# A change to a kernel

A Trainium2 kernel in raw Bass. Each change is traced through the code before it is run; then its result is given, and at the end why.

## The inputs

From the reference program:

~~~python
D_MODEL = 1024
BATCH = 1
SEQ = 128
DEPTH = 2
DEC_BATCH = 1
DEC_SEQ = 1024
PAST_LEN = 128
GRID_W = 64
N_BRANCH = 3
NA_HEADS = 8
NA_HEAD_DIM = 64
NA_WIDTH = NA_HEADS * NA_HEAD_DIM
NA_WIN_ROWS = 8
NA_WIN_COLS = 16
FNET_GROUPS = 4
FNET_GROUP_DIM = 128
FNET_WIDTH = FNET_GROUPS * FNET_GROUP_DIM
DIFF_HEADS = 4
DIFF_QK_DIM = 64
DIFF_V_DIM = 2 * DIFF_QK_DIM
DIFF_WIDTH = DIFF_HEADS * DIFF_V_DIM
BRANCH_WIDTH = 512
IN_WIDTH = 4 * NA_WIDTH + 2 * FNET_WIDTH + 4 * DIFF_WIDTH + N_BRANCH * D_MODEL
ROPE_BASE = 10000.0
EPS = 1e-6
Q_BLOCK = 128
NEG_INF = -1e30
kernel_name = "hybrid_diffusion_na_fnet_diffattn_step"
F32 = jnp.float32
_drawn_inputs = setup_inputs
def setup_inputs(seed: int = 0) -> dict:
    key = jax.random.key(seed)
    ks = jax.random.split(key, 24)
    n = jax.random.normal
    D = D_MODEL
    return {
        "x_prompt": n(ks[0], (BATCH, SEQ, D), F32),
        "x_sample": n(ks[1], (DEC_BATCH, DEC_SEQ, D), F32),
        "cache_na_k": n(ks[2], (DEC_BATCH, DEPTH, NA_HEADS, PAST_LEN, NA_HEAD_DIM), F32),
        "cache_na_v": n(ks[3], (DEC_BATCH, DEPTH, NA_HEADS, PAST_LEN, NA_HEAD_DIM), F32),
        "cache_diff_k": n(ks[4], (DEC_BATCH, DEPTH, DIFF_HEADS, PAST_LEN, 2 * DIFF_QK_DIM), F32),
        "cache_diff_v": n(ks[5], (DEC_BATCH, DEPTH, DIFF_HEADS, PAST_LEN, DIFF_V_DIM), F32),
        "c": n(ks[6], (DEC_BATCH, D), F32),
        "c_ctx": n(ks[7], (D,), F32),
        "norm_g": 1.0 + 0.02 * n(ks[8], (DEPTH, D), F32),
        "w_mod": 0.5 * D ** -0.5 * n(ks[9], (DEPTH, D, 3 * D), F32),
        "b_mod": 0.01 * n(ks[10], (DEPTH, 3 * D), F32),
        "w_in": D ** -0.5 * n(ks[11], (DEPTH, D, IN_WIDTH), F32),
        "na_rpb": 0.1 * n(ks[12], (DEPTH, NA_HEADS, 2 * NA_WIN_ROWS - 1, 2 * NA_WIN_COLS - 1), F32),
        "fnet_w": FNET_WIDTH ** -0.5 * n(ks[13], (DEPTH, FNET_WIDTH, FNET_WIDTH), F32),
        "diff_lq1": 0.1 * n(ks[14], (DEPTH, DIFF_QK_DIM), F32),
        "diff_lk1": 0.1 * n(ks[15], (DEPTH, DIFF_QK_DIM), F32),
        "diff_lq2": 0.1 * n(ks[16], (DEPTH, DIFF_QK_DIM), F32),
        "diff_lk2": 0.1 * n(ks[17], (DEPTH, DIFF_QK_DIM), F32),
        "diff_subln_g": 1.0 + 0.02 * n(ks[18], (DEPTH, DIFF_V_DIM), F32),
        "w_branch": BRANCH_WIDTH ** -0.5 * n(ks[19], (DEPTH, N_BRANCH, BRANCH_WIDTH, D), F32),
        "w_out": D ** -0.5 * n(ks[20], (DEPTH, D, D), F32),
        "final_g": 1.0 + 0.02 * n(ks[21], (D,), F32),
    }
def setup_inputs(seed=0):
    import zlib
    import numpy as np
    out = dict(_drawn_inputs(seed))
    spreads = {}
    factors = {'cache_na_k': 6.031,
     'cache_na_v': 5.075,
     'cache_diff_k': 4.796,
     'cache_diff_v': 4.496,
     'norm_g': 2.93,
     'b_mod': 4.14,
     'na_rpb': 39.32,
     'diff_lq1': 4.379,
     'diff_lk1': 5.297,
     'diff_lq2': 4.386,
     'diff_lk2': 6.101,
     'diff_subln_g': 8.0,
     'final_g': 7.519}
    for name, (base, spread) in spreads.items():
        noise = np.random.default_rng([zlib.crc32(name.encode()), seed]).standard_normal(out[name].shape)
        drawn = base * np.exp(spread * noise) if base else spread * noise
        out[name] = jnp.asarray(drawn.astype(out[name].dtype))
    for name, factor in factors.items():
        out[name] = (out[name] * factor).astype(out[name].dtype)
    return out
~~~

## The kernel

This version passes the check below. Parts that the changes do not touch are left out, as marked.

~~~python
import math
from collections import namedtuple
import numpy as np
import concourse.bass as bass
from concourse import mybir
F32 = mybir.dt.float32
F32R = mybir.dt.float32r
ALU = mybir.AluOpType
ACT = mybir.ActivationFunctionType
AX = mybir.AxisListType
P = 128
DEPTH = 2
D = 1024
KT = D // P
TL = 1024
TC = 128
T = TL + TC
TILES = T // P
LT = TL // P
CH = 384
NC = T // CH
PAST = 128
# ... lines 23 to 25 left out
HEADS = 4
BW = 512
BK = BW // P
# ... lines 29 to 36 stand in the diff
    out = []
    for kind in kinds:
        if kind == "g":
            out.append(("g", l, "", at))
            at += 1
        else:
            out.append((kind, l, ph, p + 1))
    return out
def plan():
    out = []
    for l in range(DEPTH):
        for ph in ("na", "fn", "df"):
            if ph == "fn":
                out += [("u", l, ph, g) for g in range(HEADS)]
                out += [(r, l, ph, m) for m in range(HEADS) for r in "zw"]
                continue
# ... lines 53 to 71 stand in the diff
UNIT_JOBS = [c for c in SPLIT if in_units(c)]
UNIT_NO = {c: i for i, c in enumerate(UNIT_JOBS)}
PLAIN_NO = {c: i for i, c in enumerate(c for c in UNIT_JOBS if c[0] != "z")}
# ... lines 75 to 81 left out
        steps.append([units.pop(0) for _ in range(2 if t < more else 1)])
    return steps
GATES_NA = 11
# ... lines 85 to 90 left out
        steps.append([units.pop(0) for _ in range(2 if t in two else 1)])
# ... lines 92 to 108 left out
def unit_banks():
    banks, before = {}, {}
    for l in range(DEPTH):
        for ph in ("na", "df"):
# ... lines 113 to 126 left out
BANK, BEFORE = unit_banks()
def chunk_k(c):
    return BK if c[0] in "wb" else KT
GH = TL // GW
# ... lines 131 to 133 left out
BIAS_W = 10 * P
# ... lines 135 to 138 left out
def bias_at(t):
    if t == LT:
# ... lines 141 to 147 stand in the diff
    TILE_B = P * 4
    class Place:
        def __init__(self, at):
# ... lines 151 to 159 left out
    wraw = keep("wraw", [P, 2, KT, P])
    whi = keep("whi", [P, 2, KT, P], F32R)
    wlo = keep("wlo", [P, 2, KT, P], F32R)
    ident = keep("ident", [P, P])
    ones = keep("ones", [P, P])
    eps = keep("eps", [P, 1])
    csil = keep("csil", [P, KT, 2])
    gcol = keep("gcol", [P, DEPTH, KT])
    bcol = keep("bcol", [P, DEPTH, MODS])
    subg = keep("subg", [P, DEPTH])
    modr = keep("modr", [P, MODS, 2])
# ... lines 171 to 180 left out
    pl = Place(y0)
    ysum = pl("ysum", [P, KT, T])
# ... lines 183 to 190 left out
    pl = Place(y0)
    xtok = pl("xtok", [P, TILES, D])
    wmod0 = nc.alloc_sbuf_tensor_at("wmod0", [P, 4, KT, MOD_GROUP * P], F32, offset=base)
    pl = Place(y0)
# ... lines 195 to 200 left out
    qraw = pl("qraw", [P, T])
# ... lines 202 to 206 left out
    obuf = pl("obuf", [P, T])
    stat = pl("stat", [P, 2, 8])
# ... lines 209 to 215 stand in the diff
    assert pl.at <= nc.sbuf_usable_end, pl.at - nc.sbuf_usable_end
    pl = Place(na_at)
# ... lines 218 to 230 left out
    pl = Place(y0)
# ... lines 232 to 252 left out
    pl = Place(arena0 + KT * TB)
    pl.at += 3 * TB
    oraw = pl("oraw", [P, 2, T])
    gth = pl("gth", [P, 3, T])
    assert pl.at <= nc.sbuf_usable_end, pl.at - nc.sbuf_usable_end
    xold = nc.alloc_sbuf_tensor_at("xold", [P, 2, T], F32, offset=arena0 + KT * TB + 3 * TB)
    pl = Place(y0)
# ... lines 260 to 263 left out
    pl = Place(y0)
    lamraw = nc.alloc_sbuf_tensor_at("lamraw", [P, DEPTH, 4, 64], F32, offset=base + 4 * KT * MOD_GROUP * TILE_B)
    lammul = nc.alloc_sbuf_tensor_at("lammul", [P, DEPTH, 2, 64], F32, offset=base + 4 * KT * MOD_GROUP * TILE_B + DEPTH * 4 * 64 * 4)
    ps = nc.alloc_psum_tensor("ps", [P, 8, 512], F32)
    flat = ps[:].rearrange("p b n -> p (b n)")
    def group(g):
        return ps[:, 3 * g:3 * g + NC, 0:CH]
# ... lines 271 to 277 stand in the diff
        f_store u_pair pair_copied folded x_done q_done q_copied f_hi f_lo f_ctx
        sqo_ready sso_done sso_read rso_ready out_ready o_load0 o_load1 o_hi o_lo g_load0 g_load1 g_load2 y_added
        x_load0 x_load1 y_hi y_lo fin_tr fin_rs fin_y fin_st0 fin_st1""".split()
    S = namedtuple("Semaphores", names)(*[nc.alloc_semaphore(n) for n in names])
# ... lines 282 to 285 left out
    def barrier(eng):
        barriers[eng] = barriers.get(eng, 0) + 1
        eng.drain().then_inc(S.bar, 1)
        eng.wait_ge(S.bar, 5 * barriers[eng])
    evacs = {"act": S.act_evac, "dve": S.dve_evac}
    def evacuated(*c):
        who = ROUTE[c[0]]
        return evacs[who], sum(ROUTE[x[0]] == who for x in JOBS[:JOB_NO[c] + 1])
# ... lines 294 to 307 left out
    def loaded_no(n):
        return w_load[n % 2], 16 * (n // 2 + 1)
    with nc.Block() as block:
# ... lines 311 to 325 stand in the diff
                    issued[0] += 1
# ... lines 327 to 334 stand in the diff
                    return cols(w_branch[l, i // KT], i % KT)
                if kind == "o":
                    return cols(w_out[l], i)
# ... lines 338 to 342 left out
            def keep_streaming(c):
                weights_to(CHUNK[c] + 3)
                kind, l, ph, p = c
                if kind == "g":
                    sp.wait_ge(*unit_evac(c, NC - 1))
                    src = na_gates[p % 2] if p < GATES_NA else gst
                    sp.dma_start(gates_dram[p], src[:]).then_inc(S.g_store, 16)
                if kind in "kv":
                    out = {"na": (new_na_k, new_na_v), "df": (new_diff_k, new_diff_v)}[ph]["kv".index(kind)]
# ... lines 352 to 357 stand in the diff
                    sp.wait_ge(S.x_split, 2 * n)
# ... lines 359 to 362 left out
            for out, src in ((craw[:], cvec), (gcol[:], norm_g), (bcol[:], b_mod), (subg[:], subln_g)):
                sp.dma_start(out, src).then_inc(S.setup_load, 16)
# ... lines 365 to 368 left out
            for g in range(MODS // MOD_GROUP):
                if g >= 4:
                    sp.wait_ge(S.mod_used, MOD_GROUP * (g - 3))
                cols = slice(g * MOD_GROUP * P, (g + 1) * MOD_GROUP * P)
# ... lines 373 to 376 left out
            for l in range(DEPTH):
                sp.dma_start(xs_dram.rearrange("k p t -> p k t"), xT[:]).then_inc(S.store, 16)
                weights_to(CHUNK["q", l, "na", 0] + 2)
# ... lines 380 to 386 stand in the diff
                for p in range(HEADS):
                    n, u = 2 * HEADS * l + p, l * HEADS + p
                    weights_to(CHUNK["z", l, "na", p] + 3)
                    if p + 1 < HEADS:
                        cached(l, "na", p + 1, n + 1)
# ... lines 392 to 398 stand in the diff
                sp.wait_ge(S.g_store, 16 * (l * 3 * KT + GATES_NA))
# ... lines 400 to 402 left out
                for out, src in ((tab_c[:], dft_c), (tab_x[:], dft_x), (tab_t[:], dft_t)):
                    sp.dma_start(out, src).then_inc(S.tab_load, 16)
                for m in range(HEADS):
                    weights_to(CHUNK["w", l, "fn", m] + 4)
                    sp.wait_ge(*evacuated("w", l, "fn", m))
# ... lines 408 to 411 left out
                sp.dma_start(cosT[:], rope[0]).then_inc(S.rope_load, 16)
                sp.dma_start(sinT[:], rope[1]).then_inc(S.rope_load, 16)
# ... lines 414 to 432 left out
                def gate_load(i):
# ... lines 434 to 436 left out
                    sp.dma_start(gth[:, i % 3, :], gates_dram[i]).then_inc(g_load[n % 3], 16)
                def out_load(i):
                    if i >= 2:
                        sp.wait_ge(S.o_lo, l * 3 * BK + i - 1)
# ... lines 441 to 448 stand in the diff
                    weights_to(CHUNK["b", l, "", i] + 4)
# ... lines 450 to 457 left out
                for m in range(KT):
                    weights_to(CHUNK["o", l, "", m] + 3)
                    if m >= 2:
                        sp.wait_ge(*evacuated("o", l, "", m - 2))
                        sp.dma_start(xold[:, m % 2, :], xs_dram[m]).then_inc(x_load[m % 2], 16)
                barrier(sp)
            sp.dma_start(fg[:], final_g.rearrange("(o d) -> o d", o=1).broadcast_to([P, D])).then_inc(S.fg_load, 16)
# ... lines 465 to 471 left out
        def _(pe):
            mm = nc.tensor.matmul
# ... lines 474 to 502 left out
            def first_units(l):
                cs = [("q", l, "na", 0), ("k", l, "na", 0)]
# ... lines 505 to 532 left out
            for g in range(2 * TILES):
                t, half = divmod(g, 2)
                if g >= 2:
# ... lines 536 to 548 stand in the diff
                    pe.wait_ge(S.mrow_copied, g - 1)
                for k in range(KT):
                    x = mm(ps[0:2, 5 + g % 2, :], csil[:, k, :], wmod0[:, g % 4, k, :],
                           start=(k == 0), stop=(k == KT - 1))
                x.then_inc(S.mrow_done, 1)
            def modulation_columns(g):
                pe.wait_ge(S.mrow_copied, g + 1)
                for j in range(MOD_GROUP):
                    i = g * MOD_GROUP + j
                    nc.tensor.transpose(ps[:, 7, 2 * i:2 * i + 2], mrow[:, g % 2, j * P:(j + 1) * P], ident[0:2, 0:2]
                                        ).then_inc(S.mod_used, 1)
            def sum_squares(l):
                pe.wait_ge(S.sq_added, (KT - 1) * (l + 1))
                for n in range(NC):
                    x = mm(ps[:, n, 0:CH], ones[:], sqs[:, n * CH:(n + 1) * CH], start=True, stop=True)
                x.then_inc(S.ss_done, 1)
            pe.wait_ge(S.csil_ready, 1)
# ... lines 566 to 573 left out
            for l in range(DEPTH):
# ... lines 575 to 579 left out
                for p in range(HEADS):
# ... lines 581 to 602 left out
                    def values(t):
# ... lines 604 to 607 left out
                        for j, vtile in enumerate(tiles):
                            for a, b in ((vhi, pth), (vlo, pth), (vhi, ptl)):
# ... lines 610 to 615 stand in the diff
                    values_to_rows(n, v, 1, 4)
                    unit(z, 1)
# ... lines 618 to 624 left out
                    for t, units in enumerate(na_steps(l, p)):
                        probs_t(t, 0)
# ... lines 627 to 633 stand in the diff
                barrier(pe)
                job(("u", l, "fn", 0), hhi, hlo)
                pe.wait_ge(S.tab_load, 48 * (l + 1))
                for g in range(HEADS):
# ... lines 638 to 643 left out
                    pe.wait_ge(*evacuated("u", l, "fn", g))
# ... lines 645 to 678 left out
                for h in range(HEADS):
# ... lines 680 to 727 left out
                    for t, units in enumerate(steps[1:]):
# ... lines 729 to 745 left out
                        if t % 2 or t == LT:
                            if len(units) > 1:
                                pe.wait_ge(*unit_evac(*units[0]))
# ... lines 749 to 762 stand in the diff
            for t in range(TILES):
                if t >= 4:
# ... lines 765 to 769 left out
        def _(act):
            fn = nc.scalar.activation
            split = [0]
            def split_to(s_end):
                while split[0] < min(s_end, len(SPLIT)):
                    s = split[0]
                    n, kt = CHUNK[SPLIT[s]], chunk_k(SPLIT[s])
                    act.wait_ge(*loaded_no(n))
                    if s >= 2:
                        act.wait_ge(S.w_used, s - 1)
                    fn(whi[:, s % 2, 0:kt, :], wraw[:, n % 2, 0:kt, :], ACT.Copy).then_inc(S.w_hi, 1)
                    split[0] += 1
            def projected(*c):
                split_to(SPLIT_NO[c] + 2)
                act.wait_ge(S.w_used, SPLIT_NO[c] + 1)
                return group(JOB_NO[c] % 2)
            def evacuate(c, n):
                kind, l, ph, p = c
                src, cols = ps[:, BANK[c, n], 0:CH], slice(n * CH, (n + 1) * CH)
                act.wait_ge(*unit_done(c, n))
                if kind == "z":
                    to = df_zs[p % 2] if ph == "df" else zs
                    fn(to[:, cols], src, ACT.Tanh, scale=0.5).then_inc(S.z_tanh, 1)
                elif kind == "g":
                    if n == 0:
                        at = gate_no(c)
                        if p >= GATES_NA:
                            act.wait_ge(S.g_store, 16 * at)
                        elif p >= 2:
                            act.wait_ge(S.g_store, 16 * (at - 1))
# ... lines 800 to 806 stand in the diff
                    fn(kraw[:, cols], src, ACT.Copy).then_inc(S.u_evac, 1)
                else:
# ... lines 809 to 815 stand in the diff
                    act.wait_ge(S.x_split, 2 * pair_no(l, ph, p) - 1)
                if n == 0 and kind == "k":
                    act.wait_ge(S.x_split, 2 * pair_no(l, ph, p))
                if n == 0 and kind == "v":
                    act.wait_ge(S.v_done, 3 * pair_no(l, ph, p))
                if n == NC - 1 and kind in "kv":
                    act.wait_ge(S.k_store, 32 * pair_no(l, ph, p))
            def query_high():
                fn(qh[:], qraw[:], ACT.Copy).then_inc(S.x_hi, 1)
            def key_high(n):
                act.wait_ge(S.kc_load, 16 * (n + 1))
                fn(kh[:], kraw[:], ACT.Copy).then_inc(S.x_hi, 1)
            def cached_high(n):
                act.wait_ge(S.vc_load, 16 * (n + 1))
                fn(vhi[:, TILES, :], vraw[:], ACT.Copy).then_inc(S.vc_hi, 1)
# ... lines 831 to 857 left out
            for l in range(DEPTH):
# ... lines 859 to 861 left out
                for m in range(KT):
                    act.wait_ge(S.t_ready, l * KT + m + 1)
                    for j, (a, b) in enumerate(((0, TL), (TL, T))):
                        x = fn(hhi[:, m, a:b], tn[:, m % 2, a:b], ACT.Identity, bias=modr[:, m, j:j + 1])
                    x.then_inc(S.hi_ready, 1)
# ... lines 867 to 870 left out
                act.drain()
# ... lines 872 to 875 left out
                for p in range(HEADS):
                    n, u = 2 * HEADS * l + p, l * HEADS + p
                    u0 = u * 2 * TILES
                    z = ("z", l, "na", p)
# ... lines 880 to 886 stand in the diff
                        act.wait_ge(S.na_pt, u0 + 2 * t + e + 1)
# ... lines 888 to 904 left out
                    for t, units in enumerate(na_steps(l, p)):
                        highs(t, 0)
                        highs(t, 1)
# ... lines 908 to 913 stand in the diff
                            key_high(n + 1)
# ... lines 915 to 918 left out
                for g in range(HEADS):
# ... lines 920 to 923 left out
                    for gg in ((0, 1) if g == 0 else (g + 1,) if g + 1 < HEADS else ()):
# ... lines 925 to 928 left out
                        fn(uT[:, gg % 2, TL:], u_in[:, 2, TL - 2 * CH:], ACT.Copy).then_inc(S.act_evac, 1)
# ... lines 930 to 958 left out
                def head_norm(u):
                    for c in range(NC):
                        act.wait_ge(S.sso_done, NC * u + c + 1)
                        fn(rso[:, c * CH:(c + 1) * CH], ps[:, 3 + c, 0:CH], ACT.Ln, bias=eps[:, 0:1],
                           scale=1.0 / P).then_inc(S.sso_read, 1)
# ... lines 964 to 975 left out
                for h in range(HEADS):
# ... lines 977 to 980 left out
                    def exps(t, m):
                        nk = TC if t == LT else TL + PAST
# ... lines 983 to 988 left out
                        fn(out, flat[:, 1536 * m:1536 * m + nk], ACT.Exp,
                           bias=stat[:, t % 2, m:m + 1], accum_out=stat[:, t % 2, 2 + m:3 + m]).then_inc(S.df_e, 1)
# ... lines 991 to 1066 left out
        def _(dve):
# ... lines 1068 to 1073 left out
            v.tensor_reduce(lprod[:], lammul[:], AX.X, ALU.add).then_inc(S.lprod_ready, 1)
            dve.wait_ge(S.cth_ready, 2)
            v.scalar_tensor_tensor(out=cth[:], in0=cth[:], scalar=1.0, in1=craw[:], op0=ALU.add, op1=ALU.mult)
            v.tensor_tensor(neglam[:], lexp[:, :, 1], lexp[:, :, 0], ALU.subtract)
            dve.drain()
            v.tensor_scalar(csil[:], cth[:], 0.5, None, ALU.mult).then_inc(S.csil_ready, 1)
# ... lines 1080 to 1083 left out
            for g in range(2 * TILES):
                t, half = divmod(g, 2)
                dve.wait_ge(S.xtok_done, g + 1)
                v.tensor_copy(xT[:, 4 * half:4 * half + 4, t * P:(t + 1) * P],
                              ps[:, g % 2, :].rearrange("p (k n) -> p k n", k=4)).then_inc(S.xtok_used, 1)
            for g in range(MODS // MOD_GROUP):
                dve.wait_ge(S.mrow_done, g + 1)
                if g >= 2:
                    dve.wait_ge(S.mod_used, MOD_GROUP * (g - 1))
                v.tensor_copy(mrow[:, g % 2, :], ps[0:2, 5 + g % 2, :]
# ... lines 1094 to 1102 stand in the diff
                                           op0=ALU.add, op1=ALU.mult)
                v.tensor_scalar(mul_g[:], modr[:, 2 * KT:, :], 0.25, None, ALU.mult).then_inc(S.mod_ready, 1)
                dve.drain()
                dve.wait_ge(S.rstd_ready, l + 1)
                def scaled(m):
# ... lines 1108 to 1110 left out
                    x.then_inc(S.t_ready, 1)
                def h_low(m):
                    dve.wait_ge(S.hi_ready, l * KT + m + 1)
# ... lines 1114 to 1116 left out
                    x.then_inc(S.h_ready, 1)
                scaled(0)
                for m in range(KT):
                    if m + 1 < KT:
# ... lines 1121 to 1126 stand in the diff
                    dve.wait_ge(S.z_tanh, NC * ZGATE_NO[c] + n + 1)
                    v.scalar_tensor_tensor(out=to, in0=to, scalar=1.0, in1=ps[:, BANK[c, n], 0:CH],
                                           op0=ALU.add, op1=ALU.mult).then_inc(S.z_evac, 1)
                def value_low(n, i, bank):
                    a, b = 4 * i, min(4 * i + 4, TILES)
                    dve.wait_ge(S.v_hi, 3 * n + i + 1)
                    v.tensor_tensor(vlo[:, a:b, :], ps[:, bank, 0:(b - a) * P].rearrange("p (t n) -> p t n", n=P),
                                    vhi[:, a:b, :].bitcast(F32), ALU.subtract).then_inc(S.v_lo, 1)
                for p in range(HEADS):
# ... lines 1136 to 1138 left out
                    def biased(t, e):
                        nk, at = P * len(na_tiles(t)), bias_at(t)
                        dve.wait_ge(S.na_s, u0 + 2 * t + e + 1)
# ... lines 1142 to 1149 stand in the diff
                        dve.wait_ge(S.na_e, u0 + 2 * t + e + 1)
                        v.reciprocal(st[:, 4:5], st[:, 3:4])
                        dve.drain()
                        v.tensor_scalar(sn[:, e, 0:nk], sn[:, e, 0:nk], st[:, 4:5], None, ALU.mult
                                        ).then_inc(S.na_p, 1)
                    def lows(t, e):
                        n = len(na_tiles(t))
                        dve.wait_ge(S.na_pth, u0 + 2 * t + e + 1)
                        v.tensor_tensor(ptl[:, t % 2, 0:n, e, :], ps[:, 6 + e, 0:n * P].rearrange("p (t n) -> p t n", n=P),
                                        pth[:, t % 2, 0:n, e, :].bitcast(F32), ALU.subtract).then_inc(S.na_ptc, 1)
                    def gated(t):
# ... lines 1161 to 1163 left out
                        for e in range(2):
                            r = slice(64 * e, 64 * e + 64)
                            x = v.tensor_tensor(obuf[r, P * t:P * t + P], ps[r, 4, P * e:P * e + P],
                                                zs[r, P * t:P * t + P], ALU.mult)
                        x.then_inc(S.na_o, 1)
                    value_low(n, 0, 5)
# ... lines 1170 to 1176 stand in the diff
                    normed(0, 0)
                    normed(0, 1)
                    silu_unit(z, 2)
                    for t in range(TILES):
                        lows(t, 0)
                        lows(t, 1)
                        if t + 1 < TILES:
                            biased(t + 1, 0)
# ... lines 1185 to 1190 stand in the diff
                    n = l * HEADS + g
                    for j in range(5):
# ... lines 1193 to 1246 left out
                for h in range(HEADS):
# ... lines 1248 to 1250 left out
                    def maxes(t, m):
                        nk = TC if t == LT else TL + PAST
# ... lines 1253 to 1255 left out
                    def scaled_e2(t):
                        st = stat[:, t % 2]
                        nk = TC if t == LT else TL + PAST
# ... lines 1259 to 1262 left out
                    def combined(t):
                        st = stat[:, t % 2]
                        nk = TC if t == LT else TL + PAST
# ... lines 1266 to 1268 left out
                    def lows(t, g):
                        dve.wait_ge(S.df_pth, u * (3 * LT + 1) + 3 * t + g + 1)
                        w = min(4, TILES - 4 * g) if t < LT else 1
                        at = (slice(None), slice(4 * g, 4 * g + w), slice((t % 2) * P, (t % 2 + 1) * P))
# ... lines 1273 to 1316 left out
                def out_low(i):
                    dve.wait_ge(S.o_hi, l * 3 * BK + i + 1)
                    v.tensor_tensor(oml[i // BK][:, i % BK, :], oraw[:, i % 2, :],
                                    omh[i // BK][:, i % BK, :].bitcast(F32), ALU.subtract).then_inc(S.o_lo, 1)
# ... lines 1321 to 1326 left out
                for i in range(3 * KT):
# ... lines 1328 to 1330 left out
                    dve.wait_ge(S.w_used, SPLIT_NO["b", l, "", i] + 1)
                    out = ysum[:, m, :] if b == 0 else gth[:, i % 3, :]
# ... lines 1333 to 1338 stand in the diff
                        y_low(i - 2 * KT - 2)
                y_low(KT - 2)
                y_low(KT - 1)
                for m in range(KT):
                    n = l * KT + m
                    dve.wait_ge(S.w_used, SPLIT_NO["o", l, "", m] + 1)
# ... lines 1345 to 1353 left out
                    x.then_inc(S.dve_evac, 1)
                barrier(dve)
            dve.wait_ge(S.fg_load, 16)
# ... lines 1357 to 1364 left out
        def _(pool):
            g_ = nc.gpsimd
            split = [0]
            def split_to(s_end):
                while split[0] < min(s_end, len(SPLIT)):
                    s = split[0]
                    n, kt = CHUNK[SPLIT[s]], chunk_k(SPLIT[s])
                    pool.wait_ge(S.w_hi, s + 1)
                    g_.tensor_tensor(wlo[:, s % 2, 0:kt, :], wraw[:, n % 2, 0:kt, :],
                                     whi[:, s % 2, 0:kt, :].bitcast(F32), ALU.subtract).then_inc(S.w_lo, 1)
                    split[0] += 1
            def add_squares(i):
                for m in range(1, KT):
                    if m >= 2:
                        pool.drain()
                    pool.wait_ge(S.sq_ready, i * KT + m + 1)
                    g_.tensor_tensor(sqs[:], sqs[:], sq[:, m % 2, :], ALU.add).then_inc(S.sq_added, 1)
                    yield m
            g_.memset(ident[:], 0.0)
            pool.drain()
# ... lines 1385 to 1390 left out
            for l in range(DEPTH):
                def query_low(n):
                    pool.wait_ge(S.x_hi, 2 * n + 1)
                    g_.tensor_tensor(ql[:], qraw[:], qh[:].bitcast(F32), ALU.subtract).then_inc(S.x_split, 1)
                def key_low(n):
                    pool.wait_ge(S.x_hi, 2 * n + 2)
                    g_.tensor_tensor(kl[:], kraw[:], kh[:].bitcast(F32), ALU.subtract).then_inc(S.x_split, 1)
                def cached_low(n):
# ... lines 1399 to 1422 stand in the diff
                        key_low(n + 1)
                    split_to(SPLIT_NO[cs[-1]] + 3)
# ... lines 1425 to 1438 left out
                split_to(SPLIT_NO[fillers(l, "df", 0)[0]] + 1)
                key_low(n0)
                for h in range(HEADS):
# ... lines 1442 to 1459 stand in the diff
                    if l + 1 < DEPTH and m:
# ... lines 1461 to 1476 left out
def rope_tables():
    t = np.arange(TL)
    inv = (np.float32(10000.0) ** (-np.arange(0, 32, 2, dtype=np.float32) / np.float32(32))).astype(np.float32)
    d = np.arange(P) % 64
    where = np.where((d < 32)[:, None], (t % GH)[None], (t // GH)[None]).astype(np.float32)
    ang = where * inv[d % 16][:, None]
    sign = np.where(d % 32 < 16, -1.0, 1.0)[:, None]
# ... lines 1484 to 1490 stand in the diff
        tiles = na_tiles(t)[:-1]
        kc, kr = np.arange(len(tiles) * P)[None] // GH + GC * tiles[0], np.arange(len(tiles) * P)[None] % GH
        c = GC * t + qc
# ... lines 1494 to 1503 stand in the diff
    return y.reshape(1, GW, GH, D).transpose(0, 2, 1, 3).reshape(1, TL, D)
def heads_rows(a, of):
    return np.ascontiguousarray(a.reshape(1, DEPTH, HEADS * of, P // of, TC).transpose(0, 1, 2, 4, 3))
def kernel(x_prompt, x_sample, cache_na_k, cache_na_v, cache_diff_k, cache_diff_v, c, c_ctx, norm_g, w_mod, b_mod,
           w_in, na_rpb, fnet_w, diff_lq1, diff_lk1, diff_lq2, diff_lk2, diff_subln_g, w_branch, w_out, final_g):
# ... lines 1509 to 1515 stand in the diff
        "cache_na_v": arr(cache_na_v)[0].reshape(DEPTH, HEADS, 2, PAST, 64).transpose(0, 1, 3, 2, 4).reshape(DEPTH, HEADS, PAST, P),
        "cache_diff_k": arr(cache_diff_k)[0].transpose(0, 1, 3, 2), "cache_diff_v": arr(cache_diff_v)[0],
        "cvec": np.stack([arr(c)[0].reshape(KT, P).T, arr(c_ctx).reshape(KT, P).T], -1),
        "norm_g": arr(norm_g).reshape(DEPTH, KT, P).transpose(2, 0, 1),
        "w_mod": arr(w_mod), "b_mod": arr(b_mod).reshape(DEPTH, MODS, P).transpose(2, 0, 1), "w_in": arr(w_in),
# ... lines 1521 to 1527 stand in the diff
        "y_prompt": (1, TC, D), "y_sample": (1, TL, D), "new_na_k": (DEPTH, HEADS, P, TC),
        "new_na_v": (DEPTH, HEADS, P, TC), "new_diff_k": (DEPTH, HEADS, P, TC), "new_diff_v": (DEPTH, HEADS, P, TC),
    }
    nc = bacc.Bacc("TRN2", target_bir_lowering=False, num_devices=1)
    args = [nc.dram_tensor(n, a.shape, F32, kind="ExternalInput").ap() for n, a in ins.items()]
    args += [nc.dram_tensor(n, s, F32, kind="ExternalOutput").ap() for n, s in outs.items()]
    args.append(nc.dram_tensor("xs_dram", (KT, P, T), F32, kind="Internal").ap())
    args.append(nc.dram_tensor("outs_dram", (3, BK, P, T), F32, kind="Internal").ap())
    args.append(nc.dram_tensor("gates_dram", (3 * KT, P, T), F32, kind="Internal").ap())
# ... lines 1537 to 1542 left out
~~~

## The check

Each version is built for the chip and then run in the instruction-level simulator with its race detector on. The run must end, and the outputs must be finite and agree with the reference within bounds. A version can fail by a data race, a semaphore race, a deadlock, NaN or inf, wrong values, a read of memory that it has not written, or a refusal by the build. The simulator fills memory that was never written with NaN and refuses most reads of bytes that still belong to an earlier tile.

## Change 1, to the kernel above

~~~diff
--- before.py
+++ after.py
@@ -29,8 +29,8 @@
 EPS = 1e-6
 MODS = 3 * KT
 ROUTE = {"z": "dve", "u": "act", "w": "dve", "b": "dve", "o": "dve"}
-MOD_AHEAD = 6
 MOD_GROUP = 4
+MOD_STEPS = MODS // HEADS
 def fillers(l, ph, p):
     kinds = {"na": ("qkgvg", "qkgvg", "qkgvg", "ggggg"), "df": ("qgkgvg", "qkgvg", "qkgvg", "gggggg")}[ph][p]
     at = {"na": (0, 2, 4, 6), "df": (11, 14, 16, 18)}[ph][p]
@@ -53,19 +53,14 @@
             out += [(r, l, ph, 0) for r in "qkv"]
             for p in range(HEADS):
                 out += [("z", l, ph, p)] + fillers(l, ph, p)
-        if l + 1 < DEPTH:
-            out += [("m", l + 1, "", i) for i in range(MOD_AHEAD)]
-        for i in range(3 * KT):
-            out.append(("b", l, "", i))
-            if l + 1 < DEPTH and i + MOD_AHEAD < MODS:
-                out.append(("m", l + 1, "", i + MOD_AHEAD))
+        out += [("b", l, "", i) for i in range(3 * KT)]
         out += [("o", l, "", m) for m in range(KT)]
     return out
 def in_units(c):
     return c[0] in "qkvg" or (c[0] == "z" and c[2] != "fn")
 STREAM = plan()
 CHUNK = {c: i for i, c in enumerate(STREAM)}
-SPLIT = [c for c in STREAM if c[0] != "m"]
+SPLIT = STREAM
 SPLIT_NO = {c: i for i, c in enumerate(SPLIT)}
 JOBS = [c for c in SPLIT if not in_units(c)]
 JOB_NO = {c: i for i, c in enumerate(JOBS)}
@@ -141,7 +136,7 @@
         return BIAS_AT[0] + 2 * P
     return BIAS_AT[0 if t == 0 else 2 if t == LT - 1 else 1]
 def build(nc, x_prompt, x_sample, cache_na_k, cache_na_v, cache_diff_k, cache_diff_v, cvec, norm_g, w_mod,
-          b_mod, w_in, rpb, fnet_w, lams, subln_g, w_branch, w_out, final_g, na_mask, rope, dft_c, dft_x, dft_t,
+          b_mod, w_in, rpb, fnet_w, lams, subln_g, w_branch, w_out, final_g, rope, dft_c, dft_x, dft_t,
           y_prompt, y_sample, new_na_k, new_na_v, new_diff_k, new_diff_v, xs_dram, outs_dram, gates_dram):
     base = (nc.sbuf_base + 31) // 32 * 32
     TB = T * 4
@@ -209,7 +204,10 @@
     na_at = pl.at
     gst2 = pl("gst2", [P, T])
     bias = pl("bias", [P, 2, 2, BIAS_W])
-    mask = pl("mask", [P, BIAS_W])
+    mraw = pl("mraw", [P, KT, P])
+    csilp = pl("csilp", [P, KT, 32])
+    mrow4 = pl("mrow4", [P, P])
+    fold4 = pl("fold4", [P, 2])
     sn = pl("sn", [P, 2, 4 * P])
     pth = pl("pth", [P, 2, 4, 2, P], F32R)
     ptl = pl("ptl", [P, 2, 4, 2, P], F32R)
@@ -271,7 +269,7 @@
     def by_chunk(ap):
         return ap.rearrange("p (c n) -> p c n", n=CH)
     names = """bar setup_load m_load0 m_load1 m_load2 m_load3 mrow_done mrow_copied setup_done xtok_ready xtok_used w_load0 w_load1 w_hi w_lo w_used mod_used mod_ready
-        sq_ready sq_added ss_done rstd_ready csil_ready cth_ready lprod_ready xtok_done t_ready hi_ready h_ready act_evac dve_evac th_ready masked mask_load bias_load tab_load rope_load fg_load
+        sq_ready sq_added ss_done rstd_ready csil_ready cth_ready lprod_ready xtok_done t_ready hi_ready h_ready act_evac dve_evac th_ready bias_load mr_load mr_used mr_copied mr_done mr_added csilp_ready tab_load rope_load fg_load
         kc_load vc_load vc_hi vc_lo v_done v_hi v_lo x_hi x_split rope_done store k_store o_store g_store
         un_done u_evac z_tanh z_evac
         na_s na_b na_e na_p na_pt na_pth na_ptc na_pv na_o df_s df_m df_e df_p df_pt df_pth df_ptc df_pv df_o
@@ -311,15 +309,12 @@
         @block.sync
         def _(sp):
             issued = [0]
+            mods = [0]
             def weights_to(n_end):
                 while issued[0] < min(n_end, len(STREAM)):
                     n = issued[0]
                     if n >= 2:
-                        before = STREAM[n - 2]
-                        if before[0] == "m":
-                            sp.wait_ge(S.mod_used, before[1] * MODS + before[3] + 1)
-                        else:
-                            sp.wait_ge(S.w_lo, SPLIT_NO[before] + 1)
+                        sp.wait_ge(S.w_lo, n - 1)
                     c = STREAM[n]
                     src = weight(*c).rearrange("(k p) n -> p k n", p=P)
                     sp.dma_start(wraw[:, n % 2, 0:chunk_k(c), :], src).then_inc(w_load[n % 2], 16)
@@ -327,8 +322,6 @@
             def weight(kind, l, ph, i):
                 def cols(w, m):
                     return w[:, m * P:(m + 1) * P]
-                if kind == "m":
-                    return cols(w_mod[l], i)
                 if kind == "g":
                     return cols(w_in[l], 40 + i)
                 if kind == "b":
@@ -352,6 +345,14 @@
                     src = kraw[:, TL + PAST:] if kind == "k" else vT[:, TL:]
                     sp.wait_ge(*unit_evac(c, NC - 1))
                     sp.dma_start(out[l, p], src).then_inc(S.k_store, 16)
+            def mod_to(n_end):
+                while mods[0] < n_end:
+                    i = mods[0]
+                    if i:
+                        sp.wait_ge(S.mr_used, i)
+                    sp.dma_start(mraw[:], w_mod[1, :, i * P:(i + 1) * P].rearrange("(k p) n -> p k n", p=P)
+                                 ).then_inc(S.mr_load, 16)
+                    mods[0] += 1
             def cached(l, ph, p, n):
                 ck, cv = {"na": (cache_na_k, cache_na_v), "df": (cache_diff_k, cache_diff_v)}[ph]
                 if p:
@@ -380,7 +381,6 @@
                 sp.wait_ge(S.store, 16 * (l + 1))
                 sp.wait_ge(S.h_ready, KT * (l + 1))
                 cached(l, "na", 0, 2 * HEADS * l)
-                sp.dma_start(mask[:], na_mask).then_inc(S.mask_load, 16)
                 sp.dma_start(bias[:, 0], rpb[l, 0]).then_inc(S.bias_load, 16)
                 for r in "qkv":
                     keep_streaming((r, l, "na", 0))
@@ -392,7 +392,9 @@
                         if p:
                             sp.wait_ge(S.na_b, u * 2 * TILES)
                         sp.dma_start(bias[:, (p + 1) % 2], rpb[l, p + 1]).then_inc(S.bias_load, 16)
-                    for c in fillers(l, "na", p):
+                    for j, c in enumerate(fillers(l, "na", p)):
+                        if l + 1 < DEPTH:
+                            mod_to(MOD_STEPS * p + (1, 3, 5, 6, 6)[j])
                         keep_streaming(c)
                     sp.wait_ge(S.na_o, TILES * (u + 1))
                     sp.dma_start(outs_dram[0, p], obuf[:]).then_inc(S.o_store, 16)
@@ -441,8 +443,6 @@
                     sp.dma_start(oraw[:, i % 2, :], outs_dram[i // BK, i % BK]).then_inc(o_load[i % 2], 16)
                 for i in range(BK):
                     out_load(i)
-                    if l + 1 < DEPTH:
-                        weights_to(CHUNK["m", l + 1, "", 0] + 3 + i)
                 for i in range(3):
                     gate_load(i)
                 for i in range(3 * KT):
@@ -536,13 +536,17 @@
                     pe.wait_ge(S.xtok_used, g - 1)
                 transposed(g % 2, [xtok[:, t, (4 * half + j) * P:(4 * half + j + 1) * P] for j in range(4)]
                            ).then_inc(S.xtok_done, 1)
-            def modulation(l, i):
-                n = CHUNK["m", l, "", i]
-                pe.wait_ge(*loaded_no(n))
+            def modulation(i):
+                pe.wait_ge(S.mr_load, 16 * (i + 1))
+                if i:
+                    pe.wait_ge(S.mr_added, i)
                 for k in range(KT):
-                    x = mm(ps[:, 7, 2 * i:2 * i + 2], wraw[:, n % 2, k, :], csil[:, k, :],
-                           start=(k == 0), stop=(k == KT - 1))
-                x.then_inc(S.mod_used, 1)
+                    r = slice(32 * (k % 4), 32 * (k % 4) + 32)
+                    x = mm(ps[r, 5, 0:P], csilp[:, k, :], mraw[:, k, :], start=(k < 4), stop=(k >= 4))
+                x.then_inc(S.mr_used, 1)
+            def modulation_sums(i):
+                pe.wait_ge(S.mr_copied, i + 1)
+                mm(ps[:, 5, P:P + 2], mrow4[:], fold4[:], start=True, stop=True).then_inc(S.mr_done, 1)
             def modulation_rows(g):
                 pe.wait_ge(m_load[g % 4], 16 * (g // 4 + 1))
                 if g >= 2:
@@ -610,6 +614,8 @@
                                 x = mm(ps[:, 4, 0:2 * P], a[:, vtile, :], b[:, t % 2, j], start=(j == 0 and a is vhi and b is pth),
                                        stop=(j == len(tiles) - 1 and b is ptl))
                         x.then_inc(S.na_pv, 1)
+                    if p and l + 1 < DEPTH:
+                        pe.wait_ge(S.mr_added, MOD_STEPS * p)
                     values_to_rows(n, v, 0, 5)
                     unit(z, 0)
                     pe.wait_ge(S.na_o, TILES * u)
@@ -627,7 +633,14 @@
                         probs_t(t, 1)
                         if t + 1 < TILES:
                             scores(t + 1)
+                        mod = l + 1 < DEPTH and t < MOD_STEPS
+                        if mod:
+                            if p == 0 and t == 0:
+                                pe.wait_ge(S.csilp_ready, 1)
+                            modulation(MOD_STEPS * p + t)
                         unit(*units[0])
+                        if mod:
+                            modulation_sums(MOD_STEPS * p + t)
                         values(t)
                         if len(units) > 1:
                             unit(*units[1])
@@ -749,14 +762,9 @@
                             values(t // 2)
                 square_sums((l + 1) * HEADS - 1)
                 barrier(pe)
-                if l + 1 < DEPTH:
-                    for i in range(MOD_AHEAD):
-                        modulation(l + 1, i)
                 for i in range(3 * KT):
                     b = i // KT
                     job(("b", l, "", i), omh[b], oml[b], (S.o_lo, 3 * BK * l + b * BK) if i % KT == 0 else None)
-                    if l + 1 < DEPTH and i + MOD_AHEAD < MODS:
-                        modulation(l + 1, i + MOD_AHEAD)
                 for m in range(KT):
                     job(("o", l, "", m), hhi, hlo, (S.y_lo, KT * l) if m == 0 else None)
                 barrier(pe)
@@ -800,7 +808,7 @@
                     to = na_gates[p % 2] if p < GATES_NA else gst
                     fn(to[:, cols], src, ACT.Tanh, scale=0.5).then_inc(S.u_evac, 1)
                 elif kind == "q":
-                    fn(qraw[:, cols], src, ACT.Copy, scale=-0.125 if ph == "na" else 0.125).then_inc(S.u_evac, 1)
+                    fn(qraw[:, cols], src, ACT.Copy, scale=0.125).then_inc(S.u_evac, 1)
                 elif kind == "v":
                     fn(vT[:, cols], src, ACT.Copy).then_inc(S.u_evac, 1)
                 elif n < NC - 1:
@@ -809,7 +817,7 @@
                     fn(kraw[:, n * CH:TL], src[:, 0:TL - n * CH], ACT.Copy)
                     fn(kraw[:, TL + PAST:], src[:, TL - n * CH:], ACT.Copy).then_inc(S.u_evac, 1)
                 if n == NC - 1:
-                    split_to(min(SPLIT_NO[c] + 3, SPLIT_NO["b", l, "", 0]))
+                    split_to(SPLIT_NO[c] + 3)
             def raw_free(c, n):
                 kind, l, ph, p = c
                 if n == 0 and kind == "q":
@@ -880,7 +888,7 @@
                     def exps(t, e):
                         nk = P * len(na_tiles(t))
                         act.wait_ge(S.na_b, u0 + 2 * t + e + 1)
-                        fn(sn[:, e, 0:nk], sn[:, e, 0:nk], ACT.Exp, bias=stat[:, e, 0:1], scale=-1.0,
+                        fn(sn[:, e, 0:nk], sn[:, e, 0:nk], ACT.Exp, bias=stat[:, e, 1:2],
                            accum_out=stat[:, e, 3:4]).then_inc(S.na_e, 1)
                     def highs(t, e):
                         n = len(na_tiles(t))
@@ -908,6 +916,9 @@
                         if t + 1 < TILES:
                             exps(t + 1, 0)
                             exps(t + 1, 1)
+                        if l + 1 < DEPTH and t < MOD_STEPS:
+                            act.wait_ge(S.mr_used, MOD_STEPS * p + t + 1)
+                            fn(mrow4[:], ps[:, 5, 0:P], ACT.Copy).then_inc(S.mr_copied, 1)
                         if p + 1 < HEADS and t == LT - 1:
                             query_high()
                         if p + 1 < HEADS and t == LT:
@@ -1094,9 +1105,10 @@
                               ).then_inc(S.mrow_copied, 1)
             barrier(dve)
             for l in range(DEPTH):
-                dve.wait_ge(S.mod_used, (l + 1) * MODS)
-                for j in range(2):
-                    v.tensor_tensor(modr[:, :, j], ps[:, 7, j:2 * MODS:2], bcol[:, l, :], ALU.add)
+                if l == 0:
+                    dve.wait_ge(S.mod_used, MODS)
+                    for j in range(2):
+                        v.tensor_tensor(modr[:, :, j], ps[:, 7, j:2 * MODS:2], bcol[:, l, :], ALU.add)
                 dve.drain()
                 for j in range(2):
                     v.scalar_tensor_tensor(out=mul_a[:, :, j], in0=modr[:, KT:2 * KT, j], scalar=1.0, in1=gcol[:, l, :],
@@ -1121,6 +1133,15 @@
                         dve.drain()
                         scaled(m + 1)
                     h_low(m)
+                if l + 1 < DEPTH:
+                    v.memset(csilp[:], 0.0)
+                    v.tensor_tensor(fold4[:], ident[:, 0:2], ident[:, 32:34], ALU.add)
+                    dve.drain()
+                    v.tensor_copy(csilp[:, :, 0:2], csil[:])
+                    for j in (64, 96):
+                        x = v.tensor_tensor(fold4[:], fold4[:], ident[:, j:j + 2], ALU.add)
+                        dve.drain()
+                    x.then_inc(S.csilp_ready, 1)
                 def silu_unit(c, n):
                     _, _, ph, p = c
                     to = (df_zs[p % 2] if ph == "df" else zs)[:, n * CH:(n + 1) * CH]
@@ -1142,8 +1163,9 @@
                         if t:
                             dve.wait_ge(S.na_pt, u0 + 2 * (t - 1) + e + 1)
                         v.tensor_tensor_reduce(out=sn[:, e, 0:nk], in0=ps[:, e, 0:nk], in1=bias[:, p % 2, e, at:at + nk], scale=1.0,
-                                               scalar=3.0e38, op0=ALU.add, op1=ALU.min, accum_out=stat[:, e, 0:1]
-                                               ).then_inc(S.na_b, 1)
+                                               scalar=-3.0e38, op0=ALU.add, op1=ALU.max, accum_out=stat[:, e, 0:1])
+                        dve.drain()
+                        v.tensor_scalar(stat[:, e, 1:2], stat[:, e, 0:1], -1.0, None, ALU.mult).then_inc(S.na_b, 1)
                     def normed(t, e):
                         st = stat[:, e]
                         nk = P * len(na_tiles(t))
@@ -1170,7 +1192,7 @@
                     silu_unit(z, 0)
                     value_low(n, 1, 4)
                     silu_unit(z, 1)
-                    dve.wait_ge(S.masked, u + 1)
+                    dve.wait_ge(S.bias_load, 16 * (u + 1))
                     biased(0, 0)
                     biased(0, 1)
                     value_low(n, 2, 5)
@@ -1185,6 +1207,11 @@
                             biased(t + 1, 1)
                             normed(t + 1, 0)
                             normed(t + 1, 1)
+                        if l + 1 < DEPTH and t < MOD_STEPS:
+                            i = MOD_STEPS * p + t
+                            dve.wait_ge(S.mr_done, i + 1)
+                            v.tensor_scalar(modr[:, i, :], ps[:, 5, P:P + 2], bcol[:, l + 1, i:i + 1], None, ALU.add
+                                            ).then_inc(S.mr_added, 1)
                         gated(t)
                 barrier(dve)
                 for g in range(HEADS):
@@ -1333,6 +1360,9 @@
                     v.scalar_tensor_tensor(out=by_chunk(out), in0=by_chunk(gth[:, i % 3, :]), scalar=1.0,
                                            in1=group(JOB_NO["b", l, "", i] % 2), op0=ALU.add, op1=ALU.mult
                                            ).then_inc(S.dve_evac, 1)
+                    if b:
+                        dve.drain()
+                        v.tensor_tensor(ysum[:, m, :], ysum[:, m, :], out, ALU.add).then_inc(S.y_added, 1)
                     if i < 2 * BK:
                         out_low(BK + i)
                     if i >= 2 * KT + 2:
@@ -1399,24 +1429,14 @@
                     pool.wait_ge(S.vc_hi, n + 1)
                     g_.tensor_tensor(vlo[:, TILES, :], vraw[:], vhi[:, TILES, :].bitcast(F32), ALU.subtract
                                      ).then_inc(S.vc_lo, 1)
-                def masked_bias(u, b):
-                    pool.wait_ge(S.bias_load, 16 * (u + 1))
-                    for e in range(2):
-                        x = g_.tensor_tensor(bias[:, b, e], mask[:], bias[:, b, e], ALU.subtract)
-                    x.then_inc(S.masked, 1)
                 n0 = 2 * HEADS * l
                 split_to(SPLIT_NO["z", l, "na", 0] + 1)
                 query_low(n0)
                 key_low(n0)
-                pool.wait_ge(S.mask_load, 16 * (l + 1))
-                masked_bias(l * HEADS, 0)
                 for p in range(HEADS):
                     n, cs = n0 + p, fillers(l, "na", p)
                     split_to(SPLIT_NO[cs[0]] + 1)
                     cached_low(n)
-                    split_to(SPLIT_NO[cs[1]] + 1)
-                    if p + 1 < HEADS:
-                        masked_bias(l * HEADS + p + 1, (p + 1) % 2)
                     split_to(SPLIT_NO[cs[-1]] + 2)
                     if p + 1 < HEADS:
                         query_low(n + 1)
@@ -1442,18 +1462,14 @@
                     n, cs = n0 + h, fillers(l, "df", h)
                     split_to(SPLIT_NO[cs[0]] + 1)
                     cached_low(n)
-                    split_to(SPLIT_NO[cs[-1]] + (2 if h + 1 < HEADS else 1))
+                    split_to(SPLIT_NO[cs[-1]] + 2)
                     if h + 1 < HEADS:
                         query_low(n + 1)
                         key_low(n + 1)
-                        split_to(SPLIT_NO[cs[-1]] + 3)
+                    split_to(SPLIT_NO[cs[-1]] + 3)
                 barrier(pool)
                 for i in range(3 * KT):
                     split_to(SPLIT_NO["b", l, "", i] + 2)
-                    if i >= KT:
-                        pool.wait_ge(*evacuated("b", l, "", i))
-                        g_.tensor_tensor(ysum[:, i % KT, :], ysum[:, i % KT, :], gth[:, i % 3, :], ALU.add
-                                         ).then_inc(S.y_added, 1)
                 adds = add_squares(l + 1)
                 for m in range(KT):
                     split_to(SPLIT_NO["o", l, "", m] + 2)
@@ -1484,7 +1500,6 @@
     return np.stack([np.cos(ang), np.sin(ang) * sign]).astype(np.float32)
 def window_tables(na_rpb):
     bias = np.zeros((DEPTH, 8, P, BIAS_W), np.float32)
-    mask = np.zeros((P, BIAS_W), np.float32)
     qc, qr = np.arange(P)[:, None] // GH, np.arange(P)[:, None] % GH
     start_r = np.clip(qr - WIN // 2, 0, GH - WIN)
     for t in (0, 1, LT - 1):
@@ -1494,10 +1509,10 @@
         start_c = np.clip(c - WIN_C // 2, 0, GW - WIN_C)
         seen = (kr >= start_r) & (kr < start_r + WIN) & (kc >= start_c) & (kc < start_c + WIN_C)
         at = slice(bias_at(t), bias_at(t) + len(tiles) * P)
-        mask[:, at] = np.where(seen, np.float32(0), np.float32(1e30))
+        bias[:, :, :, at] = np.where(seen, np.float32(0), np.float32(-1e30))
         where = np.nonzero(seen)
         bias[:, :, where[0], bias_at(t) + where[1]] = na_rpb[:, :, (kr - qr + WIN - 1)[where], (kc - c + WIN_C - 1)[where]]
-    return bias.reshape(DEPTH, HEADS, 2, P, BIAS_W).transpose(0, 1, 3, 2, 4), mask
+    return bias.reshape(DEPTH, HEADS, 2, P, BIAS_W).transpose(0, 1, 3, 2, 4)
 def grid_columns(x):
     return x.reshape(1, GH, GW, D).transpose(0, 2, 1, 3).reshape(1, TL, D)
 def grid_rows(y):
@@ -1509,7 +1524,7 @@
     import concourse.bacc as bacc
     from concourse.bass_utils import run_bass_kernel_spmd
     arr = np.asarray
-    rpb, na_mask = window_tables(arr(na_rpb))
+    rpb = window_tables(arr(na_rpb))
     tables = dft_tables()
     ins = {
         "x_prompt": arr(x_prompt), "x_sample": grid_columns(arr(x_sample)), "cache_na_k": arr(cache_na_k)[0].reshape(DEPTH, HEADS, 2, PAST, 64).transpose(0, 1, 2, 4, 3).reshape(DEPTH, HEADS, P, PAST),
@@ -1521,7 +1536,7 @@
         "rpb": rpb, "fnet_w": arr(fnet_w),
         "lams": np.stack([arr(diff_lq1), arr(diff_lk1), arr(diff_lq2), arr(diff_lk2)], 1),
         "subln_g": arr(diff_subln_g).T, "w_branch": arr(w_branch), "w_out": arr(w_out), "final_g": arr(final_g),
-        "na_mask": na_mask, "rope": rope_tables(), "dft_c": tables[0], "dft_x": tables[1], "dft_t": tables[2],
+        "rope": rope_tables(), "dft_c": tables[0], "dft_x": tables[1], "dft_t": tables[2],
     }
     ins = {k: np.ascontiguousarray(v) for k, v in ins.items()}
     outs = {
~~~

### Trace

1. Hunks in order.
- `MOD_AHEAD` goes and `MOD_STEPS = 24 // 4 = 6` comes in. The "m" chunks leave the stream, so `SPLIT = STREAM`.
- `mask` (5120 bytes) goes. `mraw` (4096), `csilp` (1024), `mrow4` (512) and `fold4` (8) are added.
- `masked` and `mask_load` go. `mr_load mr_used mr_copied mr_done mr_added csilp_ready` are added.
- SP gets `mod_to`. PE gets `modulation` and `modulation_sums` in bank 5. ACT copies to `mrow4`. DVE writes `modr`.
- The sign of the na scores flips: q scale, bias table, max instead of min, and the exp arguments.
- `ysum` adds move from Pool to DVE.
- The end-of-df split limits are lifted on ACT and Pool.

2. Stream. The wait for chunk n was `SPLIT_NO[STREAM[n-2]] + 1`, and with no "m" chunk this is n-1, which matches `sp.wait_ge(S.w_lo, n - 1)`. At the end of df, the last filler c makes ACT run `split_to(SPLIT_NO[c] + 3)`, which covers c, b0 and b1. SP issued b1 in `keep_streaming(c)` through `weights_to(CHUNK[c] + 3)`. The ACT split of b1 waits for w_used of index(c)+1, reached once c is used. Pool then does +2 and +3 before its barrier. All of these precede every barrier they rely on. In the b phase, i=0 loads b2 and b3, which need w_lo of b0 and b1, already done.

3. Softmax sign. Before: q·(-0.125), bias = mask - rpb, min, exp(-x + min). Now: x = s + rpb, or s - 1e30 where unseen; max; `stat[:, e, 1:2]` = -max; exp(x - max). The values are equal. The cached columns and the context block of the table stay 0. `seen` has shape (128, n) and broadcasts over the first two dims. The accumulator is drained before its negation, and that negation increments `na_b`, so ACT sees both `sn` and column 1. Column 1 for t+1 is written only after `normed(t, e)` has waited for `na_e`.

4. Arithmetic of the modulation. `csilp[:, k, :]` is [128,32] and `mraw[:, k, :]` is [128,128], so the output is [32,128] at partition 0, 32, 64 or 96. k=0..3 start and k=4..7 stop, one group per quadrant. The Trainium skill's PSUM page says a first matmul clears bits per bank and per written quadrant, so k=1 does not clear quadrant 0. `fold4[p, j]` is 1 where p % 32 == j, from four slices of `ident`. Then out[m, j] = sum over quadrants, which is the [P,2] column wanted. `bcol[:, l + 1, i:i + 1]` is a [P,1] scalar. All 24 columns get written: 6p + t for t below 6.

5. `csilp` and `fold4` are written by DVE with drains between dependent steps. The increment sits on the last add, and the csilp copy is earlier with a drain in between. PE waits for `csilp_ready` at p=0, t=0. Do these bytes alias something another engine still reads? `h_low` has waited for `hi_ready`, so `tn` is finished with. SP's store of `xT` is not waited for by DVE here. The offset of `xT` is left out. `csilp` lies beyond `na_at` plus gst2, bias and mraw (over 29 KB), so an overlap is not shown.

6. Bank 5. `value_low(n, 2, 5)` reads it before `normed(0, 0)` on DVE. PE's `probs_t(0, ...)` needs the `na_p` from that, and modulation follows it. A drain stands between, so the read has ended. ACT's v_hi is earlier still. For modulation(i), `pe.wait_ge(S.mr_added, i)` covers DVE's read, and `modulation_sums` waits for `mr_copied`, so ACT's read has ended when the start clears the bank. Before bank 5 is reused for value rows, PE waits for `mr_added` 6p. Which banks the units use is left out; no printed unit names bank 5.

7. Deadlock by hand, p=0, with 15 units over 9 steps (two in steps 0-5). SP j=0 issues mod 0 and chunk c2. j=1, `mod_to(3)`, needs mr_used 1 and 2, that is step 1 before q's last unit; these need only loaded weights. Then c3 is loaded and k's evacuation in step 2 is awaited, with mod 2 present. j=2, `mod_to(5)`, needs mr_used 4 at step 3, mod 3 being present. g's last unit is in step 4 with mod 4 present. j=3 issues mod 5 after mr_used 5, and v ends in step 5. ACT's split ahead for c3, c4 and c5 finds each load issued by then. For p=3 the gates have the same timing, and gate stores two back are issued in time. The last, t=5 with i=23, is issued by `mod_to(24)`.

8. Cross waits in step t: DVE waits for `mr_done` after `normed(t+1)`. PE reaches the sums after scores(t+1), modulation and one unit; ACT's copy comes after exps(t+1), which needs `biased(t+1)`, done earlier on DVE. `values(t)` and `gated(t)` come after on both sides. No cycle. `mrow4` is overwritten only after `mr_used` i+1, itself behind `mr_added`.

9. `modr` is overwritten during layer 0's na phase. Its readers there, `hi_ready`, `h_low` and `mul_a`/`mul_g`, are finished. Layer 1 reads it on DVE after barriers. `mod_used` has no layer-1 wait left in print.

10. `y_added` keeps 16 increments per layer, now on DVE after a drain. gth and ysum are then read in DVE order, and other waits see the same count.

11. `bias_load` is one semaphore. Pool's waits used to stand between bias loads. Can bias p+1 be issued before DVE has seen bias p? SP's own wait, `na_b` at u·18, covers only pair p-1. The DMA page warns about two transfers in flight on one semaphore. What remains is `cached(...)` before that issue: reuse of `vraw` calls for cached_low of pair p, behind ACT's `cached_high`. If that follows exps(0), it needs `na_b` and hence DVE's bias wait. Those lines are left out, so this stays open.

12. Space: the bare tensor sizes grow by 5640 - 5120 = 520 bytes. The total cannot be formed. Semaphores stay below the 256 on the core, of which some are reserved.

13. Weighing. Values, bank order and queue progress close. The riskiest new access is PE's write to bank 5 at t=0, closed by `na_p` after `value_low(n, 2, 5)`. The remaining danger is a semaphore race on `bias_load`, with unseen space or aliasing behind it. The forecast is a pass, with moderate confidence.

Verdict before the run: it passes the check (chance of passing: 66 in 100).

### Result

The version deadlocked.

~~~text
DeadlockException: Deadlock detected!
simulate(): machine quiescent with 17 timeline(s) still parked — deadlock:
  core 0 I-21540: parked on SemWait { wait: SyncWait { sync_type: semaphore, id: 134, ant_name: Some("mr_used"), wait_mode: sem_ge_imm, wait_value: Some(20), wait_reg: None }, receive_overhead_ns: 8 }
  core 0 I-25552: parked on SemWait { wait: SyncWait { sync_type: semaphore, id: 136, ant_name: Some("mr_done"), wait_mode: sem_ge_imm, wait_value: Some(20), wait_reg: None }, receive_overhead_ns: 7 }
  core 0 I-28940: parked on SemWait { wait: SyncWait { sync_type: semaphore, id: 113, ant_name: Some("w_hi"), wait_mode: sem_ge_imm, wait_value: Some(25), wait_reg: None }, receive_overhead_ns: 35 }
[cut]
~~~

## Trying a fix

DVE waits for `mr_done` 20, and an `mr_used` wait for 20 fits ACT's copy: both are modulation 19, pair 3, t=1. Pool's `w_hi` 25 is chunk 24, the third filler, which ACT splits only after evacuating the first. The other parked waits are cut. Pair 3's fillers are `ggggg`. At j=0 `mod_to(19)` issues loads up to 18, then `keep_streaming` waits for that gate's last evacuation. With 15 units likely doubled up from step 0, its last unit stands in step 1, behind `modulation(19)`, whose load SP issues only at j=1. The added tuple `(1, 3, 5, 6, 6)` fits pairs that begin with "q", where SP does not wait. Load 19 must precede pair 3's first gate wait; the tuple sets that order, and its later entries already match gates ending in steps 2, 4 and 5.

~~~diff
--- before.py
+++ after.py
@@ -395,5 +395,5 @@
                     for j, c in enumerate(fillers(l, "na", p)):
                         if l + 1 < DEPTH:
-                            mod_to(MOD_STEPS * p + (1, 3, 5, 6, 6)[j])
+                            mod_to(MOD_STEPS * p + (2 if p == HEADS - 1 else 1, 3, 5, 6, 6)[j])
                         keep_streaming(c)
                     sp.wait_ge(S.na_o, TILES * (u + 1))
~~~

Load 19 now needs only `mr_used` 19 from step 0, whose load and first two filler chunks are already issued, so PE can pass step 1 and SP's gate wait ends. Loads 20 to 23 and gate stores then keep pace. Pairs 0 to 2 are untouched. No space or semaphore is added. The risk is a fault the stop hid: a race on `bias_load`, the `modr` columns, or the branch phase with its DVE adds. A pass remains likelier. Chance of passing: 73 in 100.

The patched version passed the check.

The run confirms the order: with load 19 issued before pair 3's first gate wait, the version ends and passes; it was not run on a chip. The patch cures the fault and keeps the whole change. That the steps double up from step 0 rests on lines partly left out. The later entries of the tuple need no mending by the same count.

## Why change 1 failed

The rule comes from the code: the sync queue runs in order, so every load from that queue which the tensor queue needs ahead of an awaited unit has to be issued before `sp.wait_ge(*unit_evac(c, NC - 1))`.

Before the change this held. The na phase streamed only projection weights, and `weights_to(CHUNK[c] + 3)` stands before that wait, so the awaited gate's own chunk was always issued by then. The slices of `w_mod` travelled as "m" chunks around the branch phase, and `modulation(l + 1, i)` stood behind the `barrier(pe)` that ends the df phase, so no awaited gate unit of layer `l` stood behind it.

A chip would hang too (not run); the Trainium skill's page on debugging hangs lists unsatisfiable waits as a cause.

The trace in hindsight. Step 7 went wrong. It traced p = 0 and then wrote "For p=3 the gates have the same timing". At p = 0 the first two fillers are q and k, and `keep_streaming` has no evacuation wait for q, so `mod_to(3)` comes early. At p = 3 that wait already falls after the first filler.

The string "ggggg", the tuple `(1, 3, 5, 6, 6)` and the order of `modulation` before `unit(*units[0])` were all printed. The step's own schedule, two units in each of steps 0 to 5, was enough to find the gate's third unit in step 1.

Step 8's "No cycle" looked at the compute engines only and left out the sync queue that feeds `mr_load`. Step 13 is wrong to say that "queue progress" closes, since it rests on step 7. Step 11's open suspicion about `bias_load` was not what the run reported; the patched version passes with the same `bias_load` lines.

To carry over. When an in-order load queue gains loads placed between waits on compute progress, check for every kind of filler that each slice the compute needs before the awaited unit is issued ahead of that wait. Trace the pair whose filler order differs, not only the first pair.
